# A change to a kernel

A Trainium2 kernel in raw Bass. Each change is traced through the code before it is run; then its result is given, and at the end why.

## The inputs

From the reference program:

~~~python
D_MODEL = 1024
BATCH = 1
SEQ = 256
DEPTH = 2
N_META = 16
CHUNK = 128
D_MIX = D_MODEL
RET_HEADS = 4
RET_DK = 128
RET_DV = 128
RET_WIDTH = RET_HEADS * RET_DV
RET_THETA = 10000.0
DIFF_HEADS = 4
DIFF_D = 64
DIFF_DV = 2 * DIFF_D
DIFF_WIDTH = DIFF_HEADS * DIFF_DV
ROPE_THETA = 500000.0
ROPE_DIMS = DIFF_D // 4
D_FF = 2816
EPS = 1e-6
IN_SIZES = (
    RET_HEADS * RET_DK,
    RET_HEADS * RET_DK,
    RET_WIDTH,
    RET_WIDTH,
    DIFF_HEADS * 2 * DIFF_D,
    DIFF_HEADS * 2 * DIFF_D,
    DIFF_WIDTH,
)
D_IN = sum(IN_SIZES)
N_MIXERS = 2
N_CONV_LAYERS = (DEPTH + 1) // 2
N_ATTN_LAYERS = DEPTH // 2
CONV_WIDTH = 3
HEAD_DIM = 64
N_HEADS = D_MODEL // HEAD_DIM
DILATION_GROUPS = ((128, 1), (512, 4), (2048, 16))
N_GROUPS = len(DILATION_GROUPS)
BLOCK = 128
N_BUCKETS = 32
MAX_EXACT = N_BUCKETS // 2
MAX_DISTANCE = 2048
RMS_EPS = 1e-6
NEG_INF = -1e30
_drawn_inputs = setup_inputs
def setup_inputs(seed=0):
    out = dict(first_inputs(seed))
    for name, value in second_inputs(seed + 1).items():
        if name != "x":
            out[name + "_2"] = value
    return out
def setup_inputs(seed=0):
    import zlib
    import numpy as np
    out = dict(_drawn_inputs(seed))
    spreads = {}
    factors = {'attn_q_gain_2': 8.0, 'attn_k_gain_2': 8.0, 'norm_ffn2_2': 2.711}
    for name, (base, spread) in spreads.items():
        noise = np.random.default_rng([zlib.crc32(name.encode()), seed]).standard_normal(out[name].shape)
        drawn = base * np.exp(spread * noise) if base else spread * noise
        out[name] = __import__('jax').numpy.asarray(drawn.astype(out[name].dtype))
    for name, factor in factors.items():
        out[name] = (out[name] * factor).astype(out[name].dtype)
    return out
~~~

## The kernel

This version passes the check below. Parts that the changes do not touch are left out, as marked.

~~~python
import collections
import itertools
import math
from contextlib import ExitStack
import numpy as np
import concourse.bass as bass
from concourse import mybir
F32 = mybir.dt.float32
F32R = mybir.dt.float32r
ACT = mybir.ActivationFunctionType
ALU = mybir.AluOpType
P = 128
D = 1024
KC = D // P
# ... lines 15 to 21 left out
NRAW = 4
# ... lines 23 to 28 left out
PAIR = 256
TILES = [(0, META), (META, META + P), (META + P, T)]
NDEC = T + T - P + META
NFIRST = 6
# ... lines 33 to 146 left out
def dil_steps(places):
    found = collections.defaultdict(list)
    for b in range(KC):
        own = {**places, **{k: v for k, v in ((DIL_FIRST if b == 0 else DIL_LAST if b == KC - 1 else {}).items()) if k in places}}
        for what in DIL_ORDER:
            for n, (tile, place) in enumerate(own.get(what, ())):
                found[NT * b + tile, place].append((what, (b, n) if what[0] in "QN" else 2 * b + n))
# ... lines 154 to 156 left out
        self.stage, self.first, self.n, self.nk, self.banks = stage, first, n, nk, banks
# ... lines 158 to 160 left out
class Plan:
    def __init__(self, A):
        self.units, self.order = [], []
# ... lines 164 to 168 left out
        for s, (what, c0, _) in enumerate(STAGES):
            self.tile0.append(len(self.summed))
            if what == FFN:
                f = ffns.index(s)
                l, half = f // 2 % 2, f % 2 + 1
                if f < 4:
                    self.weights_ffn((A[f"ffn{half}_w_gate"][l], 0), (A[f"ffn{half}_w_up"][l], 0), A[f"ffn{half}_w_down"][l])
                else:
                    w = A[f"ffn{half}_w_in_2"][l]
                    self.weights_ffn((w, 0), (w, F), A[f"ffn{half}_w_out_2"][l])
                n = 4 if s else NFIRST
                for n in [n] + [1] * (2 * FCH - n):
                    self.run(s, n, KC, c0, range(8))
                for m in range(0, KC, 2):
                    self.run(s, 2, FCH, c0, range(8), m)
            elif what == MIX:
                l = mixers.index(s)
                units = {}
                for kind, i in MIX_TILES:
                    if (kind, i // 2) not in units:
                        units[kind, i // 2] = self.unit(A["w_in"][l], 0, 8, MIX_COLS[kind] + PAIR * (i // 2))
                    self.order.append((units[kind, i // 2], i % 2))
                self.weights_cols(A["w_out"][l], [PAIR * i for i in range(4)])
                firsts = [c0 if kind in ("dq", "rq", "rg") else 0 for kind, _ in MIX_TILES]
                for k in (0, 2):
                    self.run(s, 2, KC, firsts[k:k + 2], range(4))
                for k in range(4, 28):
                    self.run(s, 1, KC, firsts[k], range(4) if k < 12 else range(2), k if k < 12 else k - 12)
                m = 0
                for n in (4, 1, 1, 1, 1):
                    self.run(s, n, KC, c0, (0, 1, 4, 5, 2, 3, 6, 7), m)
                    m += n
            elif what == CONV:
                w = A["conv_w_in_2"][0]
                for i in range(4):
                    self.weights_pair(w, D + i * PAIR, w, 2 * D + i * PAIR)
                    self.weights_cols(w, [i * PAIR])
                self.weights_cols(A["conv_w_out_2"][0], [PAIR * i for i in range(4)])
                for n in [4] + [1] * 20:
                    self.run(s, n, KC, c0, range(8))
                self.out_runs(s, c0)
            else:
                first = len(self.order)
                for b in range(KC):
                    for g, i in DIL_SEQ:
                        self.order.append((self.unit(A["attn_w_qkv_2"][0], 0, 8, (3 * g + i) * D + b * P, P), 0))
                self.weights_cols(A["attn_w_out_2"][0], [PAIR * i for i in range(4)])
                for t in (0, 2):
                    self.run(s, 2, KC, c0, range(4), t)
                for t in range(4, NT * KC):
                    if t % NT < NT - 2:
                        self.run(s, 1, KC, c0, range(3), t - 4)
                    elif t % NT == NT - 2:
                        self.values(s, c0, range(3), t - 4)
                m = 0
                for n in (4, 1, 1, 1, 1):
                    self.run(s, n, KC, c0, range(8), m)
                    m += n
        self.tile0.append(len(self.summed))
        last = {}
        for t, b in enumerate(self.bank):
            self.earlier.append(last.get(b))
            last[b] = t
        self.place, self.prev = [], []
        held = [-NP + i for i in range(NP)]
        for n in range(len(self.order)):
            t = n - first
            mixed = 0 <= t < 9 * KC
            if t == 0:
                since = sorted(range(NP), key=lambda i: held[i])
                kept = max(range(NP - 2), key=lambda i: min(since.index(j) for j in range(i, i + 3)))
            if mixed and t % 9 >= 6:
                place = kept + t % 9 - 6
            else:
                place = min((i for i in range(NP) if not (mixed and kept <= i < kept + 3)), key=lambda i: held[i])
            self.place.append(place)
            self.prev.append(held[place] if held[place] >= 0 else None)
            held[place] = n
        self.through = {}
        for r in itertools.chain(*self.runs):
            for j in range(r.n):
                self.through[r.first + j] = r.piece + (j if r.pieces == r.n else r.pieces * j - 1)
# ... lines 251 to 256 stand in the diff
    def weights_pair(self, wa, ca, wb, cb):
        a, b = self.unit(wa, 0, 8, ca), self.unit(wb, 0, 8, cb)
        self.order += [(a, 0), (b, 0), (a, 1), (b, 1)]
    def weights_cols(self, w, cols):
        for c in cols:
            u = self.unit(w, 0, 8, c)
            self.order += [(u, 0), (u, 1)]
    def weights_ffn(self, gate, up, down):
        cols = range(0, F, PAIR)
        if not self.order:
            each = NFIRST // 2
            firsts = [self.unit(w, 0, 8, first, each * P) for w, first in (gate, up)]
            self.order += [(u, i) for i in range(each) for u in firsts]
            self.order += [(self.unit(w, 0, 8, first + each * P, P), 0) for w, first in (gate, up)]
            cols = range(each * P + P, F, PAIR)
        for c in cols:
            self.weights_pair(gate[0], gate[1] + c, up[0], up[1] + c)
        for i in range(D // PAIR):
            for r, n in ((0, 8), (1024, 8), (2048, 6)):
                u = self.unit(down, r, n, i * PAIR)
                self.order += [(u, 0), (u, 1)]
    def run(self, s, n, nk, c0, banks, turn=None):
        first = len(self.summed)
        turn = first - self.tile0[s] if turn is None else turn
        mm = self.spent[-1] if self.spent else 0
        own = [banks[(turn + j) % len(banks)] for j in range(n)]
        r = Run(s, first, n, nk, c0, own, len(self.spent), mm)
        for i in range(r.rounds):
            self.spent += [mm + i + 1] * n if i < r.rounds - 1 else [mm + i + 1 + j for j in range(n)]
        self.summed += [mm + r.rounds + j for j in range(n)]
        self.bank += own
        self.runs[s].append(r)
    def ahead(self, n):
        last = max(n + 1, 0)
        while last < len(self.order) and (self.prev[last] is None or self.prev[last] <= n):
            last += 1
        return last - 1
    def values(self, s, c0, banks, turn):
        first, mm = len(self.summed), self.spent[-1]
        own = [banks[(turn + j) % len(banks)] for j in range(2)]
        r = Run(s, first, 2, KC, c0, own, len(self.spent), mm)
        r.pieces = 3
        self.spent += [mm + 2] * 3
        self.summed += [mm + 1, mm + 2]
        self.bank += own
        self.runs[s].append(r)
    def out_runs(self, s, c0):
        m = 0
        for n in (3, 1, 1, 1, 1, 1):
            self.run(s, n, KC, c0, range(8), m)
            m += n
class Waits:
    def __init__(self, eng):
        self.eng, self.reached = eng, {}
    def wait_ge(self, sem, value):
        if self.reached.get(sem.name, 0) < value:
            self.eng.wait_ge(sem, value)
            self.reached[sem.name] = value
class Count:
    def __init__(self):
        self.n = 0
    def up(self, by=1):
# ... lines 319 to 325 stand in the diff
    + ["xh", "xl", "sq", "acc", "meand", "sumh", "suml", "sq2", "acc2", "norm", "root", "msr", "root2", "msr2", "rstd"]
    + ["lamw", "smm", "seb", "sexp", "sdone"]
    + ["part", "half", "gated", "silu", "factor", "prod", "ah", "al"]
    + ["shuf", "spun", "qk", "gate", "dsc", "dmax", "dexp", "dp", "turn", "at", "rsc", "rdec",
       "rgate", "zero"]
    + [f"{name}_{kind}" for kind in "dr" for name in ("tm", "vk", "mixv", "hsq", "mean", "hroot", "hms", "hn", "yh", "yl")]
    + ["cv", "cy", "cyh", "cyl"]
    + ["esq", "esh", "esl", "nmm", "nroot", "nms", "nqk", "turned", "rt", "stacked", "hsc", "hmax", "hexp", "hnorm", "htr", "hpt", "hmix", "hyh", "hyl"])
def build(nc, A, out):
    ctx = ExitStack()
    names = [0]
    def alloc(c, shape, dt=F32):
        names[0] += 1
        return c.enter_context(nc.sbuf_tensor(f"t{names[0]}", shape, dt))
    plan = Plan(A)
    T0 = plan.tile0
    with ctx:
        raw = alloc(ctx, [P, NRAW, 8, PAIR])
        whi = alloc(ctx, [P, NP, 8, P], F32R)
        wlo = alloc(ctx, [P, NP, 8, P], F32R)
        h = alloc(ctx, [P, KC, T])
        x = alloc(ctx, [P, KC, 2, T], F32R)
        acc = alloc(ctx, [P, T])
        sq = alloc(ctx, [P, 2, T])
        rs = alloc(ctx, [P, T])
        rstd = alloc(ctx, [P, T])
        vec = alloc(ctx, [P, NVEC])
        square = alloc(ctx, [P, 5, P])
        small = alloc(ctx, [P, 32])
        final = alloc(ctx, [P, 2, KC])
        mean64 = alloc(ctx, [P, P], F32R)
        meand = alloc(ctx, [P, P], F32R)
        total = alloc(ctx, [P, 2, T], F32R)
        IDENT, CENTRE, MEAN, MEAND, MEAN64 = (square[:, i, :] for i in range(5))
        eps = small[:, 0:1]
        lamv = small[:, 4:8].rearrange("p (l m) -> p l m", l=2)
        subw = small[:, 8:10]
        qkg = small[:, 10:16]
        gn = small[:, 24:32]
        block1 = ExitStack()
        with block1:
            rot = alloc(block1, [P, 4, T])
            dec = alloc(block1, [P, 4, NDEC])
            mask = alloc(block1, [P, T])
            region = ExitStack()
            with region:
                a = alloc(region, [P, FCH, 2, T], F32R)
                gs = alloc(region, [P, 2, T])
                sl = alloc(region, [P, 2, T])
                us = alloc(region, [P, 2, T])
                part = alloc(region, [P, 2, SEQ])
                oh = alloc(region, [33, NSEG, P])
                rb = alloc(region, [33, 48])
                eb = alloc(region, [NH, NSEG * P])
                lam = alloc(region, [64, 16])
                ones = alloc(region, [P, P])
            region = ExitStack()
            with region:
                qk = alloc(region, [P, 16, T])
                rotr = alloc(region, [P, 4, T])
                m1 = alloc(region, [P, 2, T])
                sh = alloc(region, [P, 2, T])
                vt = alloc(region, [P, 4, T])
                vk = alloc(region, [P, 3, 3, P])
                sm = alloc(region, [P, 2, T])
                tt = alloc(region, [P, T])
                st = alloc(region, [P, 24])
                lanes = [(alloc(region, [P, NDEC]), alloc(region, [P, T]), alloc(region, [P, T])) for _ in range(2)]
                aT0 = alloc(region, [P, T])
                yv = alloc(region, [P, T])
                y = alloc(region, [P, KC, 2, T], F32R)
            region = ExitStack()
            with region:
                c_cs = alloc(region, [P, 2, SEQ])
                c_us = alloc(region, [P, 2, SEQ])
                c_vp = alloc(region, [P, 2, SEQ + 2])
                c_cv = alloc(region, [P, 4, SEQ])
                c_y = alloc(region, [P, 2, SEQ])
                c_yy = alloc(region, [P, KC, 2, SEQ], F32R)
        region = ExitStack()
        with region:
            d_qk = alloc(region, [P, 2, 3, 2, SEQ])
            d_rt2 = alloc(region, [P, 2])
            d_vk = alloc(region, [P, 2, 2, 3, P])
            d_v12 = alloc(region, [P, 2, 4, P])
            d_sq = alloc(region, [P, 512])
            d_sqh = alloc(region, [P, 2, 512], F32R)
            d_sql = alloc(region, [P, 2, 512], F32R)
            d_rq = alloc(region, [P, 2, 512])
            d_rt = alloc(region, [P, 2, 512])
            d_bias = alloc(region, [P, 2, 2, NKEY])
            d_p = alloc(region, [P, 2, 2, NKEY])
            d_st = alloc(region, [P, 2, 8])
            d_y = alloc(region, [P, KC, 2, SEQ], F32R)
        spare, spare2 = rot, mask
        ps = ctx.enter_context(nc.psum_tensor("ps", [P, 8, 512], F32))
        scr = nc.dram_tensor("bias_rows", [NH, NSEG * P], F32, kind="Internal")
        bands = nc.dram_tensor("bias_bands", [NH, P, 2, NKEY], F32, kind="Internal")
        S = {name: ctx.enter_context(nc.semaphore(f"s_{name}")) for name in SEMS}
        at_pe, at_act, at_dve = (dil_steps(places) for places in (DIL_PE, DIL_ACT, DIL_DVE))
        ffn_of = {s: f for f, s in enumerate(plan.ffns)}
        mix_of = {s: l for l, s in enumerate(plan.mixers)}
        def f32(ap):
            return ap.bitcast(F32)
        def close(t, n, first):
            whole = t[:, :, :, :].rearrange("p k m c -> p (k m c)")
            return whole[:, first:first + n * 2 * SEQ].rearrange("p (k m c) -> p k m c", k=n, m=2)
        x_close, a_close, y_close = close(x, KC, HALF_LINE), close(a, FCH, HALF_LINE), close(y, KC, 0)
        raw_first = raw[:, 0:3, :, :].rearrange("p r k n -> p (r k n)").rearrange(
            "p (k u c) -> p k u c", k=KC, u=2)
        def parts_of(e):
            return x if start_of(e) == 0 else x_close
        def products_of(s):
            return a if STAGES[s][1] == 0 else a_close
        def mixed_of(s):
            return y if STAGES[s][1] == 0 else y_close
        def gain(e, m):
            if e == FINAL:
                return final[:, 0, m:m + 1]
            col = V_FFN1 if e == 0 else STAGES[e - 1][2]
            return vec[:, col + m:col + m + 1]
        def made(e, m):
            if e == 0:
                return S[f"h{m}"], 16
            return S["evac"], T0[e] - KC + m + 1
        def residual(e, m, c0):
            hm = h[:, m, c0:T]
            return by_place(hm) if e < NS and STAGES[e][0] == DIL else hm
        def by_place(ap):
            return ap.rearrange("p (i r) -> p r i", r=4)
        def placed(e, ap):
            return ap.rearrange("p (r i) -> p r i", r=4) if e < NS and STAGES[e][0] == DIL else ap
        def joined(s):
            return STAGES[s][1] == META, FCH * (ffn_of[s] - 3)
        def load_first(eng, k, u):
            wt, _, _, col, n = plan.units[u]
            eng.dma_start(raw_first[:, k, u, :], wt[k * P:k * P + P, col:col + n]).then_inc(S[f"first{k}"], 16)
# ... lines 463 to 469 stand in the diff
            return ap[:, 0:NFIRST, k, :].rearrange("p (s u) n -> p s u n", u=2)
# ... lines 471 to 477 stand in the diff
            return (KC - 2) * (ffn_of[s] - 3)
        def start_of(e):
            return 0 if e == 0 else STAGES[e - 1][1]
        def of_head(name, l, kind, i):
            return S[f"{name}_{kind}"], 4 * l + i + 1
        def groups(l):
            q = TILES if l == 0 else TILES[1:]
            return q[:-1], q[-1:]
        def blocks(l, i, group, n):
            each = 3 if l == 0 else 2
            return 12 * l + each * i + (each - 1) * group + n + 1
        SCORES = {META + P: 0, META: T, 0: T + P + META}
        COL = {0: META + P, META: 0, META + P: 0}
        IN_PARTS = [e for e in range(1, NS) if STAGES[e - 1][0] == FFN and STAGES[e][0] in (FFN, CONV)]
        def norm_bank(n):
            return 3 + n if n < 3 else 3
        block = ctx.enter_context(nc.Block())
        @block.sync
        def _(sp):
            w = Waits(sp)
            load_first(sp, 0, 1)
            sp.dma_start(vec[:, V_FFN1:V_FFN1 + KC], A["vec"][:, V_FFN1:V_FFN1 + KC]).then_inc(S["gains"], 16)
            for k in range(1, KC):
                load_residual(sp, k)
                load_first(sp, k, 0)
                load_first(sp, k, 1)
                if k == 2:
                    sp.dma_start(vec[:, KC:], A["vec"][:, KC:]).then_inc(S["vec"], 16)
            for u, (wt, r0, nk, col, n) in enumerate(plan.units):
# ... lines 507 to 515 stand in the diff
            w.wait_ge(S["out"], 16 * KC)
        @block.gpsimd
        def _(pool):
            w = Waits(pool)
            w.wait_ge(S[f"h{KC - 1}"], 16)
            pool.dma_start(square[:, 3, :], A["c_square"][:, 3, :]).then_inc(S["square"], 16)
            def behind(s, j):
                w.wait_ge(S["mm"], plan.summed[T0[s] + 2 * j + 1])
            behind(0, 1)
            for i in (0, 1, 2, 4):
                pool.dma_start(square[:, i, :], A["c_square"][:, i, :]).then_inc(S["squares"], 16)
            pool.dma_start(oh[:, :, :], A["c_onehot"]).then_inc(S["init"], 16)
            pool.dma_start(rb[0:32, :], A["rel_bias_2"]).then_inc(S["init"], 16)
            pool.dma_start(rb[32:33, :], A["c_ones"][0:1, 0:48]).then_inc(S["init"], 16)
            pool.dma_start(lam[:, 0:8], A["lam"]).then_inc(S["init"], 16)
            pool.dma_start(ones[:, :], A["c_ones"]).then_inc(S["init"], 16)
            for j, (o, name) in enumerate(((rot[:, :, :], "c_rot"), (dec[:, 0:2, :], "c_dec0"),
                                           (dec[:, 2:4, :], "c_dec1"), (mask[:, :], "c_mask"))):
                behind(0, 9 + 2 * j)
                pool.dma_start(o, A[name]).then_inc(S["const"], 16)
            def mixer(s):
                l, cq = mix_of[s], STAGES[s][1]
                def rotate(kind, i, n):
                    c0, q = cq if kind in ("dq", "rq") else 0, 1 if kind in ("dq", "dk") else 0
                    v, row, turned = n % 2, ROW[kind] + i, sh[:, n % 2, 0:T - c0]
                    w.wait_ge(S["shuf"], 16 * l + n + 1)
                    pool.tensor_tensor(turned, turned, rotr[:, 2 * q + 1, c0:T], ALU.mult).then_inc(S["spun"], 1)
                    w.wait_ge(S["spun"], 16 * l + n + 1)
                    w.wait_ge(S["evac"], T0[s] + MIX_TILES.index((kind, i)) + 1)
                    pool.tensor_tensor(qk[:, row, c0:T], m1[:, v, 0:T - c0], turned, ALU.add).then_inc(S["qk"], 1)
                def low_y(kind, i, c):
                    w.wait_ge(*of_head("yh", l, kind, i))
                    hi, lo = (mixed_of(s)[:, c, m, 0:T - cq] for m in range(2))
                    pool.tensor_tensor(lo, yv[:, cq:T] if kind == "d" else qk[:, i, cq:T], f32(hi), ALU.subtract).then_inc(S["yl_" + kind], 1)
                def step(what, i):
                    if what == "O2":
                        low_y("d", i, 4 + i)
                    elif what == "R6":
                        low_y("r", i, i)
                n = 0
                for k, (kind, i) in enumerate(MIX_TILES):
                    if kind in ROW:
                        rotate(kind, i, n)
                        n += 1
                    for what, head in steps_at(k, True) + steps_at(k, False):
                        step(what, head)
                for n in sorted(OUT_STEPS):
                    for what, head in OUT_STEPS[n]:
                        step(what, head)
            def ffn(s):
                f, before = ffn_of[s], joined(s)[1]
                def low_a(j):
                    w.wait_ge(S["ah"], FCH * f + j + 1)
                    pool.tensor_tensor(a_close[:, j, 1, :], us[:, j % 2, 0:SEQ], f32(a_close[:, j, 0, :]),
                                       ALU.subtract).then_inc(S["al"], 1)
                w.wait_ge(S["rstd"], s + 1)
                for j in range(FCH):
                    n = FCH * f + j + 1
                    w.wait_ge(S["silu"], n)
                    pool.tensor_tensor(sl[:, j % 2, 0:SEQ], sl[:, j % 2, 0:SEQ], rstd[:, META:T],
                                       ALU.mult).then_inc(S["factor"], 1)
                    if j:
                        low_a(j - 1)
                low_a(FCH - 1)
            def zeros(s):
                w.wait_ge(S["evac"], T0[s])
                pool.memset(aT0[:, :], 0.0).then_inc(S["zero"], 1)
                pool.memset(tt[:, :], 0.0).then_inc(S["zero"], 1)
            w.wait_ge(S["seb"], 3)
            pool.dma_start(scr.ap(), eb[:, :]).then_inc(S["scr"], 16)
            w.wait_ge(S["scr"], 16)
            zeros(plan.mixers[0])
            mixer(plan.mixers[0])
            for n in range(NH):
                for r in range(2):
                    behind(plan.ffns[1 + n // 8], 1 + 2 * (n % 8) + r)
                    for q in range(2):
                        for c, end, seg in ((0, SEQ, 3 - 2 * q - r), (SEQ, NKEY, 7)):
                            pool.dma_start(bands.ap()[n, 64 * r:64 * r + 64, q, c:end].rearrange("i (k j) -> k i j", j=64),
                                           bass.AP(scr, n * NSEG * P + seg * P + 63, [[P, (end - c) // 64], [-1, 64], [1, 64]])
# ... lines 596 to 607 left out
            def stack_values(b):
                w.wait_ge(S["evac"], T0[s] + NT * b + NT)
                for half in range(2):
                    for g in range(2):
                        pool.dma_start(d_v12[64 * g:64 * g + 64, b % 2, half:4:2, :],
                                       d_vk[64 * half:64 * half + 64, b % 2, :, 1 + g, :]).then_inc(S["stacked"], 16)
# ... lines 614 to 621 left out
        def _(act):
# ... lines 623 to 629 left out
            def highs(upto):
                while hi.n <= min(upto, len(plan.order) - 1):
                    n = hi.n
                    u, half = plan.order[n]
                    nk = plan.units[u][2]
                    w.wait_ge(*loaded(u))
                    if plan.prev[n] is not None:
                        w.wait_ge(S["mm"], plan.spent[plan.prev[n]])
                    act.activation(whi[:, plan.place[n], 0:nk, :], kept(u)[:, 0:nk, half * P:half * P + P],
# ... lines 639 to 691 left out
            def out_chunks(s):
                first = T0[s + 1] - KC
                for r in plan.runs[s]:
# ... lines 695 to 704 left out
                    if halves(s, r):
                        for j in range(r.n):
# ... lines 707 to 709 left out
                            act.activation(part[:, j, :], ps[:, r.banks[j], SEQ:2 * SEQ], ACT.Copy, scale=0.5).then_inc(S["half"], 1)
# ... lines 711 to 919 left out
            for k in range(KC):
# ... lines 921 to 923 left out
                ins = act.activation(first_pieces(whi, k), first_pieces(raw, k), ACT.Copy)
                ins.then_inc(*((S["hi_first"], 1) if k < KC - 1 else (S["hi"], NFIRST)))
            hi.up(NFIRST)
            w.wait_ge(S["vec"], 16)
            w.wait_ge(S["set"], 1)
            for m in range(KC):
                if m == 4:
                    highs(NFIRST)
# ... lines 932 to 937 left out
        def _(dve):
            w = Waits(dve)
            own, lo = Count(), Count()
            def lows(upto):
                while lo.n <= min(upto, len(plan.order) - 1):
                    n = lo.n
                    u, half = plan.order[n]
                    nk = plan.units[u][2]
                    w.wait_ge(S["hi"], n + 1)
                    dve.tensor_tensor(wlo[:, plan.place[n], 0:nk, :], kept(u)[:, 0:nk, half * P:half * P + P],
                                      f32(whi[:, plan.place[n], 0:nk, :]), ALU.subtract).then_inc(S["lo"], 1)
                    lo.up()
            def behind(tile):
                lows(plan.ahead(plan.through[tile] - 1))
            def low_x(e, m):
# ... lines 953 to 957 left out
                hi, lo = (parts_of(e)[:, m, i, 0:T - c0] for i in range(2))
                dve.scalar_tensor_tensor(placed(e, lo), hm, gain(e, m), placed(e, f32(hi)), ALU.mult, ALU.subtract).then_inc(S["xl"], 1)
# ... lines 960 to 1007 left out
            def out_chunks(s, scale):
                first, c0 = T0[s + 1] - KC, STAGES[s][1]
                for r in plan.runs[s]:
# ... lines 1011 to 1014 left out
                    for j in range(r.n):
                        m = r.first - first + j
                        w.wait_ge(S["mm"], plan.summed[r.first + j])
                        if halves(s, r):
                            w.wait_ge(S["half"], half_sums(s) + m + 1)
# ... lines 1020 to 1378 left out
            for k in range(KC):
                low_x(0, k)
                w.wait_ge(*((S["hi_first"], k + 1) if k < KC - 1 else (S["hi"], NFIRST)))
                ins = dve.tensor_tensor(first_pieces(wlo, k), first_pieces(raw, k), f32(first_pieces(whi, k)), ALU.subtract)
                ins.then_inc(*((S["lo_first"], 1) if k < KC - 1 else (S["lo"], NFIRST)))
            lo.up(NFIRST)
# ... lines 1385 to 1390 left out
            for m in range(KC):
                if m == 4:
                    lows(NFIRST)
# ... lines 1394 to 1399 left out
        def _(pe):
            w = Waits(pe)
            def matmuls(r, order, operand, ready, hook=None, each=None, side=None, own=None, both=None):
                turns = [(i, k, j) for i, k in enumerate(order) for j in range(r.n)]
                if side is not None:
                    turns.sort(key=lambda turn: (turn[0] == r.nk - 1, turn[2] == side))
                for n, (i, k, j) in enumerate(turns):
# ... lines 1407 to 1415 left out
                    if i % 8 == 0 and r.piece:
                        w.wait_ge(S["lo"], piece + 1)
# ... lines 1418 to 1421 left out
                    hi, lo = (wt[:, plan.place[piece], k % 8, :] for wt in (whi, wlo))
# ... lines 1423 to 1427 left out
                    ins = pe.matmul(o, lo, xhi, start=False, stop=i == r.nk - 1)
# ... lines 1429 to 1436 left out
            def project_first(r):
# ... lines 1438 to 1446 left out
                for k in range(1, KC):
                    w.wait_ge(S["xl"], k + 1)
                    w.wait_ge(*((S["lo_first"], k + 1) if k < KC - 1 else (S["lo"], NFIRST)))
# ... lines 1450 to 1653 left out
            def dilated(s):
                runs = plan.runs[s]
                def step(what, i):
# ... lines 1657 to 1668 left out
                    elif what == "H1":
# ... lines 1670 to 1676 left out
                        for j in range(2):
                            for half in range(2):
                                place = slice(64 * (2 * j + half), 64 * (2 * j + half) + 64)
                                for m in range(2):
                                    q, k = (d_qk[64 * m:64 * m + 64, b % 2, 0, z, :] for z in range(2))
                                    pe.matmul(ps[64 * half:64 * half + 64, 4 + 2 * m + j, 0:SEQ], q[:, place], k,
                                              start=True, stop=True)
                        for j in range(2):
                            for g in (1, 2):
                                for half in range(2):
                                    c, place = SEQ + 64 * (g - 1), slice(64 * (2 * j + half), 64 * (2 * j + half) + 64)
                                    for m in range(2):
                                        q, k = (d_qk[64 * m:64 * m + 64, b % 2, g, z, place] for z in range(2))
                                        ins = pe.matmul(ps[64 * half:64 * half + 64, 4 + 2 * m + j, c:c + 64], q, k,
# ... lines 1691 to 1716 left out
                def values(r, hook):
                    for j in range(2):
                        o, p0 = ps[:, r.banks[j], 0:3 * P].rearrange("p (g n) -> p g n", g=3), plan.place[r.piece]
                        if j == 0:
                            w.wait_ge(S["lo"], r.piece + 3)
                        w.wait_ge(S["evac"], plan.earlier[r.first + j] + 1)
                        for k in range(KC):
                            hook[j](k)
                            xhi, xlo = (x_close[:, k, m, j * P:(j + 1) * P] for m in range(2))
                            hi, lo = (wt[:, p0:p0 + 3, k, :] for wt in (whi, wlo))
                            pe.matmul(o, xhi, hi, start=k == 0, stop=False)
                            pe.matmul(o, xhi, lo, start=False, stop=False)
# ... lines 1729 to 1769 left out
def kernel(**inputs):
# ... lines 1771 to 1785 left out
    arrays.update(constants())
# ... lines 1787 to 1793 left out
~~~

## The check

Each version is built for the chip and then run in the instruction-level simulator with its race detector on. The run must end, and the outputs must be finite and agree with the reference within bounds. A version can fail by a data race, a semaphore race, a deadlock, NaN or inf, wrong values, a read of memory that it has not written, or a refusal by the build. The simulator fills memory that was never written with NaN and refuses most reads of bytes that still belong to an earlier tile.

## Change 1, to the kernel above

~~~diff
--- before.py
+++ after.py
@@ -251,6 +251,23 @@
         self.last = {}
         for n, (u, _) in enumerate(self.order):
             self.last[u] = n
+        self.rooms()
+    def rooms(self):
+        holder = {(slot, half): NFIRST - 1 for slot in range(NRAW - 1) for half in range(2)}
+        holder.update({(NRAW - 1, half): self.last[2 + half] for half in range(2)})
+        count = [0] * (2 * NRAW)
+        count[2], count[3] = 1, 1
+        self.room = [None] * NRAW
+        for u in range(NRAW, len(self.units)):
+            if self.units[u][4] == P:
+                slot, half = min(holder, key=lambda room: (holder[room], room))
+                mine = [(slot, half)]
+            else:
+                slot, half = min(range(NRAW), key=lambda i: (max(holder[i, 0], holder[i, 1]), i)), 0
+                mine = [(slot, 0), (slot, 1)]
+            count[slot + NRAW * half] += 1
+            self.room.append((slot, half, slot + NRAW * half, 16 * count[slot + NRAW * half], max(holder[m] for m in mine)))
+            holder.update({m: self.last[u] for m in mine})
     def unit(self, w, r0, nk, col, n=PAIR):
         self.units.append((w, r0, nk, col, n))
         return len(self.units) - 1
@@ -319,7 +336,7 @@
         self.n += by
         return self.n
 SEMS = (
-    [f"raw{i}" for i in range(NRAW)] + [f"{name}{i}" for name in ("first", "h") for i in range(KC)]
+    [f"raw{i}" for i in range(2 * NRAW)] + [f"{name}{i}" for name in ("first", "h") for i in range(KC)]
     + ["gains", "vec", "square", "squares", "init", "const", "scr", "bands", "bias0", "bias1", "out"]
     + ["hi", "lo", "warm", "hi_first", "lo_first", "mm", "evac", "set"]
     + ["act", "dve"]
@@ -463,7 +480,9 @@
         def load_residual(eng, k):
             eng.dma_start(h[:, k, :], A["hT"][k * P:k * P + P]).then_inc(S[f"h{k}"], 16)
         def loaded(u):
-            return S[f"raw{u % NRAW}"], 16 * ((u + 2) // NRAW)
+            if u < NRAW:
+                return S[f"raw{u}"], 16
+            return S[f"raw{plan.room[u][2]}"], plan.room[u][3]
         def first_pieces(ap, k):
             if ap is raw:
                 return raw_first[:, k, :, :].rearrange("p u (s n) -> p s u n", n=P)
@@ -471,7 +490,8 @@
         def kept(u):
             if u < NRAW:
                 return raw[:, 3, :, (u - 2) * P:(u - 1) * P]
-            return raw[:, u % NRAW, :, :]
+            slot, half = plan.room[u][0:2]
+            return raw[:, slot, :, half * P:PAIR]
         def halves(s, r):
             return STAGES[s][0] == FFN and joined(s)[0] and r.first + r.n < T0[s + 1]
         def half_sums(s):
@@ -507,9 +527,9 @@
                 if u < 2:
                     continue
                 if u >= NRAW:
-                    w.wait_ge(S["lo"], max(plan.last[u - NRAW] + 1, NFIRST))
+                    w.wait_ge(S["lo"], plan.room[u][4] + 1)
                 sp.dma_start(kept(u)[:, 0:nk, 0:n], wt[r0:r0 + nk * P, col:col + n].rearrange(
-                    "(k p) n -> p k n", p=P)).then_inc(S[f"raw{u % NRAW}"], 16)
+                    "(k p) n -> p k n", p=P)).then_inc(loaded(u)[0], 16)
             for m in range(KC):
                 w.wait_ge(S["evac"], T0[NS] - KC + m + 1)
                 sp.dma_start(out[m * P:(m + 1) * P, :], h[:, m, META:T]).then_inc(S["out"], 16)
~~~

### Trace

1. The hunks in order.
 - `Plan.rooms()` is added and called after `self.last`; it gives each unit from 4 on a raw slot, a half, a semaphore index, a count and the piece that must be consumed first.
 - `SEMS` grows from `raw0..raw3` to `raw0..raw7`.
 - `loaded(u)` takes semaphore and target from `plan.room`; units 2 and 3 keep `raw2`, `raw3` at 16.
 - `kept(u)` takes slot and half from `plan.room`.
 - The SP load loop waits `lo >= room[4] + 1` and increments `loaded(u)[0]`.

2. The first units and pieces. `weights_ffn` starts with an empty order and `each = 3`. Units 0 and 1 are 384 columns wide. Pieces 0 to 5 are (0,0),(1,0),(0,1),(1,1),(0,2),(1,2). Units 2 and 3 are 128 wide and form pieces 6 and 7, so `last[0]=4`, `last[1]=5`, `last[2]=6`, `last[3]=7`. After that come 256-wide pairs: 4,5 then 6,7, and so on. `raw_first` covers slots 0 to 2: 3·8·256 = 6144 elements equals 8·2·384. Units 2 and 3 lie in slot 3, columns 0:128 and 128:256.

3. The initial holders. Slots 0 to 2 get `NFIRST - 1 = 5` in both halves. `holder[3,0] = last[2] = 6` and `holder[3,1] = last[3] = 7`. These agree with where the bytes lie. `count[2]` and `count[3]` start at 1, since units 2 and 3 each put 16 on `raw2` and `raw3`, although both sit in slot 3.

4. The first trips of `rooms()`.
 - Unit 4: slot maxima 5,5,5,7, so slot 0, semaphore 0, target 16, wait piece 5.
 - Unit 5: slot 1, semaphore 1, target 16, wait piece 5. Slot 0 is now held to unit 4's last piece, 10.
 - Unit 6: slot 2, semaphore 2, target 32, wait piece 5.
 - Unit 7: slot 3, semaphore 3, target 32, wait piece 7.
 So SP waits `lo >= 6` for units 4, 5 and 6, and `lo >= 8` for unit 7.

5. Is the memory safe for unit 6? Slot 2 held only columns of units 0 and 1. Their readers are the ACT copies through `first_pieces(raw, k)` and the DVE subtractions, the last of which raises `lo` to 6 by `NFIRST`. DVE waits for the matching `hi_first`/`hi` before each subtraction. The bytes are free at `lo >= 6`, so no data race here.

6. Is the semaphore safe for unit 6? Unit 2's DMA raises `raw2` by 16, and ACT's `highs` waits `w.wait_ge(*loaded(u))`, that is `raw2 >= 16`, before piece 6. Unit 6's DMA raises the same `raw2`. Before the change its wait was `max(plan.last[2] + 1, NFIRST) = 7`, which needed piece 6 to have been subtracted, hence ACT past its `raw2 >= 16`. The new wait is 6, which needs only pieces 0 to 5.

7. Does anything else place unit 6's issue after that wait? SP reaches unit 6 after units 2 to 5, all DMA starts plus the wait `lo >= 6`; no SP line printed waits on `raw2`. DVE's loop to `lo = 6` does `low_x(0, k)`, waits `hi_first`/`hi`, and subtracts. ACT's loop raises `hi` to 6 at k = 7, before `highs(NFIRST)` is called at `m == 4` of the later loop, where `raw2 >= 16` is met. The lines before each first copy (921 to 923) are left out; the printed lines show no dependence on `raw2`. So `lo = 6` can be reached while unit 2's transfer is still in flight and before ACT has passed its wait.

8. Does the shared SP queue order the two increments? Unit 2 is started earlier on the same queue. The Trainium skill's page on DMA states that completion is not FIFO per issuing engine, that each of up to 16 engines posts its own +1, and that two DMAs in flight on one semaphore can fill each other's count. Both transfers have 128 partitions, so 16 engines each. Some of unit 6's +1s may arrive while one engine of unit 2 is late; `raw2` reaches 16 and ACT reads slot 3 columns 0:128 with a part still missing. The wait can be met by different increments. This holds from the program order, not from a particular timing.

9. Unit 3 and unit 7 share `raw3`. Unit 7 waits `lo >= 8`, which needs piece 7, hence ACT past `raw3 >= 16`. This one is ordered. Units 4 and 5 are first on `raw0` and `raw1`, so nothing precedes them.

10. A middle trip: unit 8. Its candidates are slots held to 10, 11, 14, 15, since the pieces of units 4,5 are 8 to 11 as (4,0),(5,0),(4,1),(5,1). It takes slot 0 with target 32 and wait `lo >= 11`. The previous user of `raw0` is consumed by then. From here a slot's previous user on the same semaphore is always its previous holder, so units that follow are ordered.

11. The 128-wide units of the dilated stage. Half 0 uses semaphore `slot`, half 1 uses `slot + 4`. A half-1 load waits for the holder of its half, and an earlier half-1 user was consumed before any later holder. A 256-wide unit waits for both halves. `kept(u)` gives `raw[:, slot, :, 128:256]` for half 1, with `0:n` and `half * P` of piece half 0 staying within 128 columns; for half 0 it gives 256 columns, sliced to 128. Legal and within bounds.

12. Could SP stall for ever? Each load waits for the earliest-freed holder, which for the printed pair orders precedes its own pieces, as with unit 8 waiting for piece 10 before its own piece 16. The `MIX_TILES` order is left out, so that part is not traced. Four more semaphores are a small growth, and no SBUF is added.

13. Weighing. Space, slices and buffer reuse close. The one fault is at unit 6: the room is released by pieces 0 to 5, while its semaphore still has unit 2's 16 pending, and no printed line orders them. Slot and semaphore diverge only for this unit. The race detector judges order, so the forecast is a semaphore race on `raw2`, met near the start of the run; wrong bytes in piece 6 would be only a possible consequence.

Verdict before the run: it fails with a semaphore race (chance of passing: 14 in 100).

### Result

The version failed with a semaphore race.

~~~text
SemaphoreRace: Activation (I-1826) waits for semaphore $102 s_raw2 >= 16, which can be met by SP (I-76) (incremented it to 16) and also by SP (I-81) (incremented it to 32): on hardware the wait may pass after either.
~~~

## Trying a fix

Steps 6 to 8 found this fault. I-76 is likely unit 2's load, I-81 unit 6's, and I-1826 ACT's piece 6. Units 2 and 3 need the semaphores of their own rooms, `raw3` and `raw7`, so that the piece wait that frees bytes also orders the counts.

~~~diff
--- before.py
+++ after.py
@@ -257,5 +257,5 @@
         holder.update({(NRAW - 1, half): self.last[2 + half] for half in range(2)})
         count = [0] * (2 * NRAW)
-        count[2], count[3] = 1, 1
+        count[NRAW - 1], count[2 * NRAW - 1] = 1, 1
         self.room = [None] * NRAW
         for u in range(NRAW, len(self.units)):
@@ -482,5 +482,5 @@
         def loaded(u):
             if u < NRAW:
-                return S[f"raw{u}"], 16
+                return S[f"raw{NRAW * (u - 1) - 1}"], 16
             return S[f"raw{plan.room[u][2]}"], plan.room[u][3]
         def first_pieces(ap, k):
~~~

Unit 6 becomes the first user of `raw2`, target 16. Unit 7 keeps `raw3` at 32 behind `lo >= 8`, after ACT's wait for unit 2. The next half-1 load in slot 3 takes `raw7` at 32, behind the holder that followed unit 3. Initial counts match, and no semaphore is added. What remains is a fault hidden in the later rooms or the `MIX_TILES` order, which cannot be traced; the earliest-free choice makes that unlikely. Chance of passing: 87 in 100.

The patched version passed the check.

The pass confirms that moving units 2 and 3 to `raw3` and `raw7` removes the race, and the check found no second fault; the patched version was not run on a chip. It cures the fault and keeps the change's earlier release: unit 6 still waits only for `lo >= 6`, and its increment now goes to a semaphore on which no earlier wait is pending. The two edits were run only together. Unit 3 had no race of its own, since unit 7's `lo >= 8` already ordered `raw3`; it had to leave `raw3` because unit 2 now uses that semaphore, and two loads sharing it with a target of 16 each could meet each other's wait. The counts in the message settle which loads it names: on `raw2` only unit 2's load brings the count to 16 and only unit 6's brings it to 32, and the only wait for 16 is the one before unit 2's piece 6.

## Why change 1 failed

An increment that a wait did not count is safe when it is ordered after the wait, or after the increments that the wait counted. Unit 6's increment had neither order. The message shows the rule, and the Trainium skill's page on DMA gives its ground: a shared queue does not order completions.

Before the change, the wait `max(plan.last[u - NRAW] + 1, NFIRST)` gave 7. That needed piece 6, and so Activation past its wait. A chip could be harmed: piece 6 could be copied from an incomplete transfer (not run).

The trace in hindsight. The forecast before the run was right, by the right cause. Step 6 decided it, comparing the new wait of 6 with the former 7, and step 8 gave the hardware reason.

Step 13 is wrong in "Slot and semaphore diverge only for this unit", said of unit 6: unit 6 has slot 2 and `raw2`. The mismatch is unit 2's (slot 3, `raw2`), and unit 3 also departs from the scheme, sitting in slot 3 half 1 on `raw3` instead of `raw7`. The patched version aligns both.

Step 10's "always its previous holder" fails for half 1: a 256-wide holder raises `raw{slot}`, not `raw{slot + 4}`. Step 11 covers that case.

Step 7 leaned on left-out lines before the first copies; the failing run settles that they give no order. Step 12 left `MIX_TILES` untraced; the patched version's run ended, so its order causes no stall there.

To carry over. When a change reassigns buffer slots and their DMA semaphores, check for each semaphore, the first loads included, that its next increment is ordered after the wait on the previous count, or after the increments which that wait counts; a free buffer does not by itself show either.
